# A change to a kernel

A Trainium2 kernel in raw Bass. Each change is traced through the code before it is run; then its result is given, and at the end why.

## The inputs

From the reference program:

~~~python
D_MODEL = 1024
BATCH = 1
SEQ = 512
DEPTH = 1
FOX_HEADS = 8
FOX_HEAD_DIM = 64
FOX_WIDTH = FOX_HEADS * FOX_HEAD_DIM
DIFF_HEADS = 4
DIFF_QK_DIM = 64
DIFF_V_DIM = 2 * DIFF_QK_DIM
DIFF_WIDTH = DIFF_HEADS * DIFF_V_DIM
BRANCH_WIDTH = 512
N_BRANCHES = 2
BLOCK_Q = 128
ROPE_THETA = 10000.0
NORM_EPS = 1e-6
SUBLN_EPS = 1e-5
SPLIT_SIZES = [
    FOX_WIDTH,
    FOX_WIDTH,
    FOX_WIDTH,
    FOX_HEADS,
    FOX_WIDTH,
    DIFF_HEADS * 2 * DIFF_QK_DIM,
    DIFF_HEADS * 2 * DIFF_QK_DIM,
    DIFF_WIDTH,
    DIFF_WIDTH,
    N_BRANCHES * D_MODEL,
]
N_IN = sum(SPLIT_SIZES)
SPLIT_POINTS = [int(v) for v in np.cumsum(SPLIT_SIZES)[:-1]]
MEM_LEN = 256
A_HEADS = 8
A_HEAD_DIM = 64
A_WIDTH = A_HEADS * A_HEAD_DIM
MOBA_BLOCK = 256
MOBA_TOPK = 3
Q_BLOCK = 128
G_HEADS = 4
G_WIDTH = D_MODEL - A_WIDTH
G_HEAD_V = G_WIDTH // G_HEADS
G_KEY_WIDTH = G_WIDTH // 2
G_HEAD_K = G_KEY_WIDTH // G_HEADS
G_GATE_RANK = 16
G_GATE_NORM = 16.0
G_CHUNK = 64
X_HEADS = 4
def setup_inputs(seed=0):
    out = dict(first_inputs(seed))
    for name, value in second_inputs(seed + 1).items():
        if name != "x":
            out[name + "_2"] = value
    return out
def setup_inputs(seed=0):
    import zlib
    import numpy as np
    out = dict(_drawn_inputs(seed))
    spreads = {}
    factors = {'b_gate_2': 3.925,
     'g_norm_2': 4.151,
     'norm_xattn_2': 8.0,
     'norm_mem_2': 8.0,
     'norm_mlp_2': 6.568}
    for name, (base, spread) in spreads.items():
        noise = np.random.default_rng([zlib.crc32(name.encode()), seed]).standard_normal(out[name].shape)
        drawn = base * np.exp(spread * noise) if base else spread * noise
        out[name] = __import__('jax').numpy.asarray(drawn.astype(out[name].dtype))
    for name, factor in factors.items():
        out[name] = (out[name] * factor).astype(out[name].dtype)
    return out
~~~

## The kernel

This version passes the check below. Parts that the changes do not touch are left out, as marked.

~~~python
from contextlib import ExitStack
import math
import numpy as np
import concourse.bass as bass
from concourse import mybir
F32 = mybir.dt.float32
F32R = mybir.dt.float32r
BF16 = mybir.dt.bfloat16
I32 = mybir.dt.int32
ALU = mybir.AluOpType
ACT = mybir.ActivationFunctionType
AX = mybir.AxisListType.X
P = 128
T = 512
NT = T // P
D = 1024
KT = D // P
MEM = 256
HD = 64
FF_CHUNKS = 4
# ... lines 21 to 30 left out
HALF = 1024
# ... lines 32 to 35 left out
class Plan:
# ... lines 37 to 42 left out
    def half(self, name, n=1, raw=True):
# ... lines 44 to 59 left out
    def t_halves(self, name, kind, n=1):
        for _ in range(n):
            self.group(name, kind)
            self.half(name)
# ... lines 64 to 115 left out
        self.unit, self.group, self.part, self.place = unit, group, part, place
def filling_at(attention, m):
    place = 0
# ... lines 119 to 135 left out
    return fill, head
BEHIND_LEVEL = [("ka2", 0), ("rg", 0), ("ka2", 1), ("rg", 1), ("rg", 2), ("rg", 3)]
BY_TILES = [(0, 0), (0, 1), (1, 0), (1, 1), (0, 2), (0, 3), (1, 2), (1, 3)]
# ... lines 139 to 148 stand in the diff
def make_plan():
    p = Plan()
    p.m_quarters("va", "AD")
    p.t_halves("fa", "D")
    p.t_halves("qa", "AD", 2)
    p.t_halves("ka", "AD", 2)
    p.attention("fox_pv", "AD", 32, 1, "fox")
    p.t_halves("qb", "AD", 4)
    p.t_halves("kb", "AD", 4)
    p.m_quarters("vb", "AD")
    p.attention("diff_pv", "A", 16, 1, "diff")
    p.t_halves("zb", "A")
    for _ in range(4):
        p.t_halves("gates", "A", 4)
# ... lines 163 to 169 left out
    p.t_halves("kg", "A")
    p.group("gup", "D", 2)
    p.group("bias", "D")
    p.t_halves("kg", "A")
    p.m_quarters("vg", "A")
    p.t_halves("qa2", "AD", 2)
    for name, _ in BEHIND_LEVEL:
        p.t_halves(name, "A" if name == "rg" else "AD")
    p.m_quarters("va2", "AD")
    p.attention("moba_pv", "AD", 32, 1, "moba")
    p.m_products("out2", "D", 2)
    p.t_halves("kx", "AD", 8)
    p.m_quarters("vx", "AD", 2, tiles=2)
    p.t_halves("xq", "AD", 4)
# ... lines 184 to 190 stand in the diff
S0 = {"fox": 0, "diff": 32, "moba": 64, "x": 96}
R0 = {"norm1": 0, "fox": 8, "diff": 40, "mix": 56, "moba": 64, "mem": 96, "nx": 100, "x": 108, "nmlp": 124}
H0 = {"norm1": 0, "mix": 4, "mem": 8, "nx": 10, "nmlp": 14}
# ... lines 194 to 197 left out
    half = HD // 2
# ... lines 199 to 212 left out
    def __init__(self, half=0, step=0, act=0, dve=0):
        self.half, self.step, self.act, self.dve = half, step, act, dve
HERE = Offsets()
def gate_offsets(i):
    return Offsets(half=i * 12, step=i * 16, act=i * 8, dve=i * 8)
def two_blocks_kernel(nc, a, out):
# ... lines 219 to 230 left out
    G, K_, ST, AN, DN = PLAN.groups, PLAN.kind, PLAN.group_step, PLAN.act_n, PLAN.dve_n
    U, LAST, RAW, OF_RAW = PLAN.halves, PLAN.half_last_step, PLAN.raw_of, PLAN.half_of_raw
    with ExitStack() as ctx:
# ... lines 234 to 246 left out
        def sem(name):
            return ctx.enter_context(nc.semaphore(name))
# ... lines 249 to 251 left out
        B = {}
        act8 = [P, KT, T]
        B |= region(
            [("h_hi", act8, F32R), ("h_lo", act8, F32R)],
            [("yg_hi", [P, 4, T], F32R), ("yg_lo", [P, 4, T], F32R), ("x_acc", [P, NT, D], F32)],
            [("junk3", [P, T], BF16), ("gain3", [P, D], F32)])
        B |= region(
            [("q_st", act8, F32R), ("k_hh", act8, F32R), ("k_l", act8, F32R),
             ("v_hl", [P, NT, 2 * T], F32R), ("z_b", [P, 4, T], F32)],
            [("y_hi", act8, F32R), ("y_lo", act8, F32R), ("m_hi", act8, F32R), ("m_lo", act8, F32R)],
# ... lines 262 to 264 left out
            [("pad_g", [P, 12 * T], F32), ("g_q", [P, 2, T], F32), ("g_k", [P, 2, T], F32), ("g_b", [P, 2, T], F32),
             ("g_d", [P, 2, 2, T], F32), ("g_z", [P, 2, 2, T], F32), ("g_qe", [P, 2, T], F32),
             ("g_v", [P, NT, T], F32), ("g_mask", [P, len(LEVELS) + 1, P], I32)],
# ... lines 268 to 274 stand in the diff
            [("pt_hi", [P, 2, PT_COLS], F32R), ("pt_lo", [P, 2, PT_COLS], F32R), ("p0", [P, P_COLS], F32),
             ("px", [P, P_COLS + 2 * T], F32)],
            [("x_m", [P, NT, D], F32), ("h_m", [P, 2, D], F32), ("y_m", [P, NT, D], F32)],
# ... lines 278 to 318 left out
        lin = ctx.enter_context(nc.psum_tensor("lin", [P, 4, T], F32))
# ... lines 320 to 327 left out
        lin_step = sem("lin_step")
        act_evac = sem("act_evac")
        dve_evac = sem("dve_evac")
# ... lines 331 to 396 left out
        ge_done = sem("ge_done")
        gz_done = sem("gz_done")
        mem_in_s = sem("mem_in_s")
# ... lines 400 to 410 stand in the diff
            return ap.bitcast(F32)
        def blocks(buf, slot, i):
            base = buf[:, slot, P * i:P * i + P]
# ... lines 414 to 454 left out
        def split_done(engine, u, off=HERE):
            engine.wait_ge(w_lo_s, u + 1 + off.half)
        def slot_free(engine, u, off=None):
            if u >= SLOTS:
                engine.wait_ge(lin_step, LAST[u - SLOTS] + (off or HERE).step)
        assert gate_offsets(1).half % SLOTS == 0
        def w_raw_of(u):
# ... lines 462 to 467 stand in the diff
        def down_step(it, n, part=1):
            if n == len(DOWN) - 1:
                return LAST[down_half(it, n, 1)] - 1 + part
            return LAST[down_half(it, n, part)]
        def u_block(row, col):
            return B["u_raw"][:, 4 * col:4 * col + 4, 256 * row:256 * row + 256]
        def down_bank(name, tile):
            g0 = G["mlp"][0]
            return {"z": sc[:, tile, :], "q": tr[:, tile, :], "r": lin[:, (g0 + tile) % 4, :],
                    "v": lin[:, (g0 + 2 + tile) % 4, :]}[name]
        block = ctx.enter_context(nc.Block())
        @block.sync
        def _(sp):
            def load_half(u, src, off=None):
# ... lines 482 to 484 left out
                if off is not None:
                    sp.sem_inc(w_slot_free, 1)
                k, n = src.shape[1], src.shape[2]
                dst = w_raw_of(u)[:, :].rearrange("p (k n) -> p k n", k=k)
                sp.dma_start(dst, src).then_inc(w_loaded[r % 2], 16)
            for t in range(NT):
                sp.dma_start(B["x_m"][:, t, :], x_in[:, t, :]).then_inc(x_in_s[t], 16)
            for u in range(2):
                load_half(u, source(*PLAN.half_name[u]))
            for n, name in enumerate(("lambda_q1", "lambda_k1", "lambda_q2", "lambda_k2")):
                sp.dma_start(B["lam_v"][:, n, :], a[name][0:1, :].partition_broadcast(P)).then_inc(small_in2, 16)
            with nc.allow_non_contiguous_dma(reason="one column of a few hundred bytes each"):
                sp.dma_start(b_forget[0:8, :], column("b_forget")).then_inc(small_in, 16)
                sp.dma_start(g_subln[:, :], column("g_subln")).then_inc(small_in, 16)
                sp.dma_start(b_gate[:, :], a["b_gate_2"].rearrange("l (t p) -> p (l t)", p=P)).then_inc(small_in, 16)
                sp.dma_start(g_gain[:, :], column("g_norm_2")).then_inc(small_in, 16)
            sp.dma_start(rp_table[0:32, :], a["rp_table_2"]).then_inc(small_in, 16)
            for u in range(2, U["gates"][0]):
                load_half(u, source(*PLAN.half_name[u]))
            with sp.Fori(0, 2) as i:
# ... lines 505 to 510 left out
            for u in range(U["out1"][0], U["mlp"][0]):
                load_half(u, source(*PLAN.half_name[u]))
            def load_down(it, place, part):
                if it == 0:
# ... lines 515 to 523 stand in the diff
                    .then_inc(wd_loaded[2 * place + part], 16)
# ... lines 525 to 534 stand in the diff
            sp.wait_ge(out_done, 16 * NT)
            sp.wait_ge(x1_parked, 16 * NT)
            sp.wait_ge(beta_out, 32)
        @block.gpsimd
        def _(pool):
            own = [0]
            def link(ins):
                own[0] += 1
                ins.then_inc(pool_self, 1)
# ... lines 544 to 548 left out
            def normalise(v, s, p):
                pool.wait_ge(s_rec, v + 1)
                pool.tensor_scalar(p, p, rden[:, s:s + 1], 1.0, ALU.mult, ALU.mult).then_inc(s_norm, 1)
# ... lines 552 to 579 left out
            def keys_of(name, n, c):
                pool.wait_ge(act_evac, AN[G[name][c]])
# ... lines 582 to 592 left out
            for c in range(8):
                pool.wait_ge(act_evac, AN[G["qb"][0] + c])
# ... lines 595 to 597 left out
                pool.tensor_tensor(t_b, t_b, B["rope_s"][:, :], ALU.mult).then_inc(rot_mul, 1)
# ... lines 599 to 621 left out
            for h in range(4):
                ins = pool.memset(diagonal(B["g_a"], h), 0.0)
            ins.then_inc(gla_const, 1)
# ... lines 625 to 634 left out
            for t in range(NT):
                root(N0["nx"] + t)
            for m in range(16):
# ... lines 638 to 678 stand in the diff
        def _(pe):
            def bank(g, cols=T):
                return lin[:, g % 4, 0:cols]
            def claim(g, off=HERE):
# ... lines 683 to 685 left out
                if "D" in K_[k]:
                    pe.wait_ge(dve_evac, DN[k] + off.dve)
                else:
                    pe.wait_ge(act_evac, AN[k] + off.act)
# ... lines 690 to 732 left out
            def gate_group(u, g, first, off):
                if first is not None:
                    pe.wait_ge(act_evac, AN[g - 4] + off.act)
                    pe.wait_ge(dve_evac, DN[G["gates"][0] - 1] - 3 + first + off.dve)
# ... lines 737 to 833 left out
            def heads_ready(q, k, h, place):
                pe.wait_ge(dve_evac, max(DN[G[q][h // 2]], DN[G[k][h // 2]]))
# ... lines 836 to 841 left out
            def stacked_values(g, g_v, r, h, values):
                claim(g)
                pe.wait_ge(dve_evac, DN[g_v])
# ... lines 845 to 852 left out
            def attention(name, tiles, scores, turn, values):
                for m in range(tiles + 5):
# ... lines 855 to 859 left out
                    if at is not None:
# ... lines 861 to 865 left out
                        elif phase == "xo_a":
                            if at.place == 4:
                                pe.wait_ge(dve_evac, DN[G["x_pv"][3]])
# ... lines 869 to 909 left out
            pe.wait_ge(dve_evac, DN[G["vb"][3]])
# ... lines 911 to 946 left out
            pe.wait_ge(act_evac, AN[G["glr"][0]])
# ... lines 948 to 1051 left out
            def x_scores(m):
                h, i = m // 4, m % 4
                s = S0["x"] + m
                if i == 0:
                    pe.wait_ge(dve_evac, DN[G["xq"][2 * h + 1]])
# ... lines 1057 to 1066 left out
            def x_values(h):
                pe.wait_ge(tr_lo, R0["x"] + 4 * h + 4)
                for dv in range(2):
                    g = G["x_pv"][2 * h + dv]
                    claim(g)
                    for j in range(2):
                        c = slice(256 * h + P * dv, 256 * h + P * dv + P)
                        k = slice(T * j, T * j + T)
                        mm = three(bank(g), B["xv_hi"][:, j, c], B["xv_lo"][:, j, c], B["xpt_hi"][:, h % 2, k],
# ... lines 1076 to 1078 left out
            pe.wait_ge(dve_evac, DN[G["x_pv"][7]])
# ... lines 1080 to 1083 left out
            def mlp_down(it):
                for n, product in enumerate(DOWN):
                    pe.wait_ge(u_lo_s, UP_SPLITS * it + product.splits)
                    if n == 0:
# ... lines 1088 to 1104 stand in the diff
                        for k in range(2):
                            f = 2 * part + k
                            mm = three(down_bank(product.banks, tile), B["u_hi"][:, product.side, f, c],
                                       B["u_lo"][:, product.side, f, c], wh[:, k, :], wl[:, k, :],
                                       f == 0, f == 3)
                        return mm
                    if n < len(DOWN) - 1:
                        for part in range(2):
                            split_done(pe, down_half(it, n, part))
# ... lines 1114 to 1116 left out
                    else:
                        for tile in range(2):
                            for part in range(2):
                                split_done(pe, down_half(it, n, part))
                                mm = part_of_tile(part, tile)
                            mm.then_inc(lin_step, 1)
            start_on_half("nmlp", lambda t: B["h_m3"][:, t - 2, :], [("mlp", n) for n in range(4)], (1, 2))
# ... lines 1124 to 1132 stand in the diff
        def _(act):
            own = [0]
            def link(ins):
                own[0] += 1
                ins.then_inc(act_self, 1)
# ... lines 1138 to 1140 left out
            def bank(g, cols=T):
                return lin[:, g % 4, 0:cols]
            def after_vector(g, off=HERE):
                act.wait_ge(dve_evac, DN[g] + off.dve)
# ... lines 1145 to 1152 left out
            def row(name):
                return a[name][0:1, :].partition_broadcast(P) if len(a[name].shape) == 2 else \
                    a[name].rearrange("(o d) -> o d", o=1).partition_broadcast(P)
            def square_sum(q, n, x, junk, half=0):
                if q > 0:
                    act.wait_ge(sq_done, q)
                act.activation(junk, x, ACT.Square, accum_out=sumsq[:, n, half:half + 1]).then_inc(sq_done, 1)
# ... lines 1160 to 1165 left out
            def q_hi(place, x, c, scale, heads=(0, 1)):
                for head in heads:
                    rows = slice(64 * head, 64 * head + 64)
                    ins = act.activation(queries(place, 2 * c + head)[rows], x[rows], ACT.Copy, scale=scale)
                return ins
            def k_hi(place, x, c, heads=(0, 1)):
                for head in heads:
                    rows = slice(64 * head, 64 * head + 64)
                    ins = act.activation(keys(place, 2 * c + head)[rows], x[rows], ACT.Copy)
# ... lines 1175 to 1205 left out
            def lower_half(g, tmp):
                act.activation(tmp, lin[64:128, g % 4, :], ACT.Copy).then_inc(act_evac, 1)
# ... lines 1208 to 1211 left out
            def copy_lin(g, out, scale=1.0):
                step(g)
                act.activation(out, bank(g), ACT.Copy, scale=scale).then_inc(act_evac, 1)
            def head_squares(y, sq):
                for h in range(4):
                    act.activation(sq(h), y[:, h, :], ACT.Square).then_inc(sq_t, 1)
# ... lines 1218 to 1224 left out
            def values_hi(name):
                for t in range(NT):
# ... lines 1227 to 1229 left out
                    act.activation(out, bank(g).rearrange("p (h d) -> p h d", h=8), ACT.Copy).then_inc(act_evac, 1)
# ... lines 1231 to 1251 left out
            act.wait_ge(dve_evac, DN[G["fa"][0]])
            soft_log(B["y_0"][0:8, 0, :], B["y_0"][0:8, 1, :], B["y_0"][0:8, 2, :], fa_ln)
            next_hi("fa", 0)
            def queries_hi(name, c):
                step(G[name][c])
                q_hi(place_of(name), bank(G[name][c]), c, HD ** -0.5).then_inc(act_evac, 1)
            def keys_hi(name, c):
                step(G[name][c])
                k_hi(place_of(name), bank(G[name][c]), c).then_inc(act_evac, 1)
# ... lines 1261 to 1289 left out
            def second_head_hi(names, k):
                g, c = G[names[k // 2]][2 + k % 2], 2 + k % 2
                place = place_of(names[0])
                ins = q_hi(place, bank(g), c, HD ** -0.5, (1,)) if k < 2 else k_hi(place, bank(g), c, (1,))
                ins.then_inc(act_evac, 1)
# ... lines 1295 to 1307 left out
            act.wait_ge(act_evac, AN[G["za"][3]])
# ... lines 1309 to 1311 left out
            def rope_hi_part(c):
                act.wait_ge(rope_done, c + 1)
                x = B["t_a"][:, c % 2, :]
                ins = q_hi(1, x, c, HD ** -0.5) if c < 4 else k_hi(1, x, c - 4)
                ins.then_inc(rope_hi, 1)
            for c in range(8):
# ... lines 1318 to 1321 left out
                for quarter in range(4):
                    rows = slice(32 * quarter, 32 * quarter + 32)
                    other = 32 * (quarter ^ 1)
                    ins = act.activation(B["t_b"][rows, c % 2, :], lin[other:other + 32, g % 4, :], ACT.Copy)
                ins.then_inc(act_evac, 1)
# ... lines 1327 to 1437 left out
            act.activation(B["g_lr"][0:16, :], lin[0:16, G["glr"][0] % 4, :], ACT.Copy).then_inc(act_evac, 1)
# ... lines 1439 to 1444 left out
            act.wait_ge(dve_evac, DN[G["gup"][1]])
# ... lines 1446 to 1493 left out
            act.wait_ge(act_evac, AN[G["rg"][3]])
# ... lines 1495 to 1497 left out
            for h in range(4):
                act.wait_ge(pv_done, h + 1)
                act.activation(B["g_d"][:, h // 2, h % 2, :], sum_bank(h), ACT.Square).then_inc(sq_t, 1)
# ... lines 1501 to 1552 left out
            for t in range(NT):
                for c in (2 * t, 2 * t + 1):
                    step(G["kx"][c])
                    act.activation(B["xk_hi"][:, c, :], bank(G["kx"][c], MEM), ACT.Copy).then_inc(act_evac, 1)
# ... lines 1557 to 1608 left out
            for t in range(2, 4):
                turned_tile_hi("nmlp", t, B["h_hi"])
            def down_hi(it, k):
                n, part = divmod(k, 2)
# ... lines 1613 to 1620 stand in the diff
                if k + 4 < OPS:
                    down_hi(it, k + 4)
                elif it + 1 < FF_CHUNKS:
                    split_hi(U["mlp"][8 * (it + 1) + k + 4 - OPS])
            def u_sum_hi(it, n, side, block):
                act.wait_ge(s_made, 4 * it + n + 1)
                act.activation(B["u_hi"][:, side, :, :], u_block(*block), ACT.Copy).then_inc(u_hi_s, 1)
            for it in range(FF_CHUNKS):
                for c in range(8):
                    g = G["mlp"][8 * it + c]
# ... lines 1631 to 1637 stand in the diff
                    else:
                        act.activation(B["u_hi"][:, A12:A22 + 1, c - 4, :], u.rearrange("p (r t) -> p r t", r=2),
                                       ACT.Copy).then_inc(u_hi_s, 1)
                        down_hi(it, c - 4)
                    if c == 5:
                        u_sum_hi(it, 0, S3, (0, 0))
# ... lines 1644 to 1659 stand in the diff
                x = B["x_res"][:, tile, T * half:T * half + T]
                squares[0] += 1
# ... lines 1662 to 1670 stand in the diff
        def _(dve):
            own = [0]
            def link(ins):
                own[0] += 1
                ins.then_inc(dve_self, 1)
# ... lines 1676 to 1683 left out
            def bank(g, cols=T):
                return lin[:, g % 4, 0:cols]
            def after_scalar(g, off=HERE):
                dve.wait_ge(act_evac, AN[g] + off.act)
            def variance(n, halves=1, done=var_done):
# ... lines 1689 to 1691 left out
                dve.tensor_scalar(var[:, n:n + 1], src, 1.0 / D, EPS, ALU.mult, ALU.add).then_inc(done, 1)
            def normed(name, t, out, x, gain, places=2):
# ... lines 1694 to 1697 left out
                dve.scalar_tensor_tensor(out, x, rstd[:, n:n + 1], gain, ALU.mult, ALU.mult).then_inc(h_ready, 1)
            def turned_tile_lo(name, t, hi, lo):
                for half in range(2):
# ... lines 1701 to 1703 left out
                    dve.tensor_tensor(lo[:, k, c], tr[:, r % 2, :].rearrange("p (b c) -> p b c", b=4),
                                      as_f32(hi[:, k, c]), ALU.subtract).then_inc(tr_lo, 1)
# ... lines 1706 to 1713 left out
            def k_lo(place, x, c):
                for head in range(2):
                    rows = slice(64 * head, 64 * head + 64)
                    ins = lo_part(keys_rest(place, 2 * c + head)[rows], x[rows], keys(place, 2 * c + head)[rows])
                return ins
            def queries_lo(name, c):
                after_scalar(G[name][c])
                q_lo(place_of(name), bank(G[name][c]), c, HD ** -0.5).then_inc(dve_evac, 1)
            def keys_lo(name, c):
                after_scalar(G[name][c])
                k_lo(place_of(name), bank(G[name][c]), c).then_inc(dve_evac, 1)
# ... lines 1725 to 1730 left out
            def probs_lo(r, m):
                h, i = m // 4, m % 4
                dve.wait_ge(tr_hi, r + 1)
                dve.tensor_tensor(blocks(B["pt_lo"], h % 2, i),
                                  tr[:, r % 2, 0:P * (i + 1)].rearrange("p (j c) -> p j c", c=P),
                                  as_f32(blocks(B["pt_hi"], h % 2, i)), ALU.subtract).then_inc(tr_lo, 1)
# ... lines 1737 to 1753 left out
            def stacked_out(name, tmp):
                def f(h):
                    g = G[name][h]
                    after_scalar(g)
                    dve.tensor_tensor(B["y_0"][64 * (h % 2):64 * (h % 2) + 64, h // 2, :], lin[0:64, g % 4, :],
                                      tmp[0:64, h % 2, :], ALU.add).then_inc(dve_evac, 1)
# ... lines 1760 to 1770 left out
            def values_lo(name):
                for t in range(NT):
# ... lines 1773 to 1775 left out
                    dve.tensor_tensor(v[:, :, 1, :], bank(g).rearrange("p (h d) -> p h d", h=8),
                                      as_f32(v[:, :, 0, :]), ALU.subtract).then_inc(dve_evac, 1)
            def head_norms(n, y, root, heads=range(4)):
                for h in heads:
                    dve.wait_ge(root_done, 4 * n + h + 1)
                    dve.tensor_tensor(y[:, h, :], y[:, h, :], root(h), ALU.mult).then_inc(y_norm, 1)
# ... lines 1782 to 1811 left out
            dve.tensor_reduce(lam_d[:, :], pairs[:, :, 0, :], AX, ALU.add).then_inc(lam_ready, 1)
# ... lines 1813 to 1821 left out
            dve.tensor_scalar(fx, lin[0:8, g % 4, :], b_forget[0:8, :], None, ALU.add).then_inc(dve_evac, 1)
# ... lines 1823 to 1845 left out
            dve.wait_ge(dve_evac, DN[G["fox_pv"][7]])
            dve.wait_ge(za_silu, 1)
            for c in range(4):
                y = B["y_0"][:, c, :]
                dve.tensor_tensor(y, y, B["y_1"][:, c, :], ALU.mult).then_inc(ya_gated, 1)
            dve.wait_ge(rope_in, 32)
            def rope_lo_part(c):
                dve.wait_ge(rope_hi, c + 1)
                x = B["t_a"][:, c % 2, :]
                ins = q_lo(1, x, c, HD ** -0.5) if c < 4 else k_lo(1, x, c - 4)
                ins.then_inc(rope_lo, 1)
            for c in range(8):
# ... lines 1858 to 1862 left out
                dve.tensor_tensor(x, bank(g), B["rope_c"][:, :], ALU.mult).then_inc(dve_evac, 1)
# ... lines 1864 to 2033 left out
            last = B["g_b"][:, :, P - 1:T:P].rearrange("p t (n o) -> p t n o", o=1)
            b4 = B["g_b"][:, :, :].rearrange("p t (n c) -> p t n c", c=P)
            for dt in range(2):
                ins = dve.tensor_tensor(B["g_d"][:, 0, dt, :].rearrange("p (n c) -> p n c", c=P),
# ... lines 2038 to 2045 left out
            for dt in range(2):
# ... lines 2047 to 2049 left out
                ins = dve.tensor_scalar(kx[:, 2, :], kd[:, P:2 * P], g_tail[:, dt, 2:3], None, ALU.mult)
            ins.then_inc(gz_done, 1)
# ... lines 2052 to 2097 left out
            def moba_fill(k):
# ... lines 2099 to 2106 left out
                dve.tensor_tensor(x, x, bank(G["out2g"][k - 4]), ALU.add).then_inc(dve_evac, 1)
# ... lines 2108 to 2129 left out
            def add_to_x(g, t, j, off=HERE):
                step(g, off)
                x = B["x_res"][:, t, T * j:T * j + T]
                dve.tensor_tensor(x, x, bank(g), ALU.add).then_inc(dve_evac, 1)
            def moba_part(n):
# ... lines 2135 to 2137 left out
                dve.tensor_tensor(B["x_res"][:, t, c], B["x_acc"][:, t, c], bank(g), ALU.add).then_inc(dve_evac, 1)
            dve.wait_ge(y_lo_s, 16)
            dve.wait_ge(dve_evac, DN[G["out2g"][7]])
# ... lines 2141 to 2158 left out
            for t in range(NT):
                for c in (2 * t, 2 * t + 1):
                    after_scalar(G["kx"][c])
                    lo_part(B["xk_lo"][:, c, :], bank(G["kx"][c], MEM), B["xk_hi"][:, c, :]).then_inc(dve_evac, 1)
# ... lines 2163 to 2166 left out
            for j in range(2):
                for q in range(3):
                    next_lo("vx", 4 * j + q)
                for t in range(2):
                    g, c = G["vx"][2 * j + t], slice(T * j, T * j + T)
                    after_scalar(g)
                    lo_part(B["xv_lo"][:, t, c], bank(g), B["xv_hi"][:, t, c]).then_inc(dve_evac, 1)
                next_lo("vx", 4 * j + 3)
            def x_queries_lo(c):
                g = G["xq"][c]
                after_scalar(g)
                lo_part(B["xq_lo"][:, c, :], bank(g), B["xq_hi"][:, c, :], (D // 4) ** -0.5).then_inc(dve_evac, 1)
# ... lines 2179 to 2181 left out
            def x_lo(m):
# ... lines 2183 to 2186 left out
                dve.tensor_tensor(lo, tr[:, r % 2, 0:MEM].rearrange("p (j c) -> p j c", j=2), as_f32(hi),
                                  ALU.subtract).then_inc(tr_lo, 1)
            def x_out_lo(h):
                for dv in range(2):
                    g = G["x_pv"][2 * h + dv]
                    after_scalar(g)
                    lo_part(B["h_lo"][:, 2 * h + dv, :], bank(g), B["h_hi"][:, 2 * h + dv, :]).then_inc(dve_evac, 1)
# ... lines 2194 to 2230 left out
            def down_lo(it, k):
                n, part = divmod(k, 2)
                u = down_half(it, n, part)
                dve.wait_ge(w_hi_s, u + 1)
                lo_part(w_lo[u % SLOTS][:, :], wd(DOWN[n].place, part), w_hi[u % SLOTS][:, :]).then_inc(w_lo_s, 1)
            def behind_down_lo(it, k):
                if k + 4 < OPS:
                    down_lo(it, k + 4)
                elif it + 1 < FF_CHUNKS:
                    split_lo(U["mlp"][8 * (it + 1) + k + 4 - OPS])
            def u_sum_lo(it, count, side, block):
                dve.wait_ge(u_hi_s, UP_SPLITS * it + count)
                lo_part(B["u_lo"][:, side, :, :], u_block(*block), B["u_hi"][:, side, :, :]).then_inc(u_lo_s, 1)
            def of_x(row, col):
# ... lines 2245 to 2262 stand in the diff
                        split_lo(U["mlp"][8 * it + c + 4])
                    else:
# ... lines 2265 to 2296 stand in the diff
                dve.scalar_tensor_tensor(x, x, rstd[:, r:r + 1], B["gain3"][:, :], ALU.mult, ALU.mult)\
                    .then_inc(final_ready, 1)
            dve.wait_ge(gain_in[5], 16)
# ... lines 2300 to 2323 left out
~~~

## The check

Each version is built for the chip and then run in the instruction-level simulator with its race detector on. The run must end, and the outputs must be finite and agree with the reference within bounds. A version can fail by a data race, a semaphore race, a deadlock, NaN or inf, wrong values, a read of memory that it has not written, or a refusal by the build. The simulator fills memory that was never written with NaN and refuses most reads of bytes that still belong to an earlier tile.

## Change 1, to the kernel above

~~~diff
--- before.py
+++ after.py
@@ -139,10 +139,11 @@
 class Product:
     def __init__(self, banks, side, splits, place):
         self.banks, self.side, self.splits, self.place = banks, side, splits, place
-A11, A12, A22, S1, S2, S3, S4 = range(7)
-B11, B12, B21, B22 = range(4)
+A11, A12, A22, S1, S2, S3 = range(6)
+S4 = A11
+B11, B12, B21, B22, T1 = range(5)
 DOWN = [Product("z", A11, 4, B11), Product("q", S3, 7, B12), Product("r", A12, 9, B21), Product("z", S2, 10, B11),
-        Product("v", A22, 9, B21), Product("z", S1, 11, B11), Product("q", S4, 12, B22)]
+        Product("v", A22, 9, B21), Product("z", S1, 11, T1), Product("q", S4, 12, B22)]
 OPS = 2 * len(DOWN)
 UP_SPLITS = 12
 FINAL_ORDER = [2, 3, 0, 1]
@@ -184,7 +185,7 @@
     p.attention("x_pv", "AD", 16, 2, "x")
     p.m_by_tiles("xo_b", "D")
     for _ in range(FF_CHUNKS):
-        p.t_halves("mlp", "AD", 8)
+        p.t_halves("mlp", "A", 8)
         p.seven_products("down")
     return p
 PLAN = make_plan()
@@ -268,7 +269,8 @@
             [("qk2", [P, 4, 3, 2, T], F32R), ("v_hl2", [P, NT, 2 * T], F32R), ("z_2", [P, 2, T], F32)],
             [("xq_hi", act8, F32R), ("xq_lo", act8, F32R), ("xk_hi", [P, KT, MEM], F32R),
              ("xk_lo", [P, KT, MEM], F32R), ("xv_hi", [P, 2, D], F32R), ("xv_lo", [P, 2, D], F32R)],
-            [("u_raw", act8, F32), ("u_hi", [P, 7, 4, 256], F32R), ("u_lo", [P, 7, 4, 256], F32R)],
+            [("u_raw", act8, F32), ("u_hi", [P, 6, 4, 256], F32R), ("u_lo", [P, 6, 4, 256], F32R),
+             ("wd_t1", [P, 2, HALF], F32)],
             [("pad_z", [P, 34 * T], F32), ("bias_b", [P, 4 * 256], F32R)])
         small = [P, T]
         B |= region(
@@ -400,11 +402,15 @@
         u_hi_s = sem("u_hi_s")
         u_lo_s = sem("u_lo_s")
         wd_loaded = [sem(f"wd_loaded{i}") for i in range(8)]
-        t_made = sem("t_made")
+        t1_made = sem("t1_made")
+        t2_made = [sem(f"t2_made{i}") for i in range(2)]
+        t3_made = [sem(f"t3_made{i}") for i in range(2)]
+        t4_made = [sem(f"t4_made{i}") for i in range(2)]
+        u_square = sem("u_square")
         s_made = sem("s_made")
         m1_copied = sem("m1_copied")
         down_read = sem("down_read")
-        x_added = sem("x_added")
+        partial_added = sem("partial_added")
         final_ready = sem("final_ready")
         out_done = sem("out_done")
         def as_f32(ap):
@@ -462,6 +468,8 @@
             return w_raw[RAW[u] % 2]
         def wd(place, part):
             i = 2 * place + part
+            if place == T1:
+                return B["wd_t1"][:, part, :]
             return B["wd_a"][:, i, :] if i < 2 else B["wd_b"][:, i - 2, :]
         def down_half(it, n, part):
             return U["down"][OPS * it + 2 * n + part]
@@ -515,9 +523,12 @@
                     sp.wait_ge(tr_done, R0["nmlp"] + 8)
                     sp.wait_ge(sq_done, Q0["nmlp"] + 4)
                 else:
-                    last = {B11: 5, B12: 1, B21: 4, B22: 6}[place]
+                    last = {B11: 3, B12: 1, B21: 4, B22: 6}[place]
                     split_done(sp, down_half(it - 1, last, part))
-                    sp.wait_ge(t_made, 8 * (it - 1) + 8)
+                    if place == B11:
+                        sp.wait_ge(t4_made[part], 16 * it)
+                    elif place == B12:
+                        sp.wait_ge(t2_made[part], 16 * it)
                 dst = wd(place, part).rearrange("p (k n) -> p k n", k=2)
                 row, col = divmod(place, 2)
                 sp.dma_start(dst, m_source(w_down, D * it + T * row + 256 * part, T * col))\
@@ -525,10 +536,12 @@
             for it in range(FF_CHUNKS):
                 for c in range(8):
                     load_half(U["mlp"][8 * it + c], t_source(w_up, it * D + P * c))
-                    if c >= 3:
-                        for place, part in {3: [(B12, 0)], 4: [(B22, 0), (B12, 1)], 5: [(B22, 1), (B11, 0)],
-                                            6: [(B11, 1), (B21, 0)], 7: [(B21, 1)]}[c]:
-                            load_down(it, place, part)
+                    blocks_behind = {3: [(B12, 0), (B11, 0)], 4: [(B22, 0), (B12, 1)], 5: [(B11, 1), (B22, 1)],
+                                     6: [(B21, 0)], 7: [(B21, 1)]} if it == 0 else \
+                        {0: [(B12, 0)], 1: [(B11, 0)], 2: [(B12, 1)], 3: [(B11, 1)], 4: [(B22, 0)], 5: [(B22, 1)],
+                         6: [(B21, 0)], 7: [(B21, 1)]}
+                    for place, part in blocks_behind.get(c, []):
+                        load_down(it, place, part)
             for n, t in enumerate(FINAL_ORDER):
                 sp.wait_ge(final_ready, n + 1)
                 sp.dma_start(x_out[:, t, :], B["x_res"][:, t, :]).then_inc(out_done, 16)
@@ -638,41 +651,19 @@
                 normalise(V0["x"] + m, S0["x"] + m, B["xp"][:, m % 4, :])
             for t in range(NT):
                 root(N0["nmlp"] + t)
-            def weights_sum(it, n, out, x, y, op):
+            for it in range(FF_CHUNKS):
                 for part in range(2):
-                    pool.tensor_tensor(wd(out, part), wd(x, part), wd(y, part), op).then_inc(t_made, 1)
-                    pool.wait_ge(t_made, 8 * it + 2 * n + part + 1)
-            def u_sum(it, n, out, x, y, op):
-                pool.tensor_tensor(u_block(*out), u_block(*x), u_block(*y), op).then_inc(s_made, 1)
-                pool.wait_ge(s_made, 4 * it + n + 1)
-            def add_partial(it, n, row, col, partial):
-                x = B["x_res"][:, 2 * row:2 * row + 2, T * col:T * col + T]
-                pool.tensor_tensor(x, x, B[partial][:, :, :], ALU.add).then_inc(x_added, 1)
-                pool.wait_ge(x_added, 4 * it + n + 1)
-            for it in range(FF_CHUNKS):
-                for place in (B22, B12):
-                    for part in range(2):
-                        pool.wait_ge(wd_loaded[2 * place + part], 16 * (it + 1))
-                weights_sum(it, 0, B12, B22, B12, ALU.subtract)
-                pool.wait_ge(u_lo_s, UP_SPLITS * it + 4)
-                u_sum(it, 0, (0, 0), (0, 0), (1, 0), ALU.subtract)
-                split_done(pool, down_half(it, 0, 1))
-                weights_sum(it, 1, B11, B12, B11, ALU.add)
-                pool.wait_ge(u_lo_s, UP_SPLITS * it + 9)
-                u_sum(it, 1, (1, 0), (1, 0), (1, 1), ALU.add)
-                u_sum(it, 2, (1, 1), (1, 1), (0, 0), ALU.subtract)
-                pool.wait_ge(m1_copied, 2 * it + 2)
-                add_partial(it, 0, 0, 0, "u2")
-                split_done(pool, down_half(it, 2, 1))
-                weights_sum(it, 2, B21, B21, B11, ALU.subtract)
-                u_sum(it, 3, (0, 1), (0, 1), (1, 1), ALU.subtract)
-                split_done(pool, down_half(it, 3, 1))
-                weights_sum(it, 3, B11, B22, B11, ALU.subtract)
-                pool.wait_ge(down_read, 14 * it + 6)
-                add_partial(it, 1, 1, 0, "u3")
-                add_partial(it, 2, 1, 1, "u3")
-                pool.wait_ge(down_read, 14 * it + 12)
-                add_partial(it, 3, 0, 1, "u2")
+                    pool.wait_ge(t1_made, 2 * it + part + 1)
+                    pool.wait_ge(wd_loaded[2 * B22 + part], 16 * (it + 1))
+                    pool.dma_start(wd(B12, part), wd(B22, part), accum_op=ALU.add).then_inc(t3_made[part], 16)
+                for part in range(2):
+                    pool.wait_ge(t3_made[part], 16 * (it + 1))
+                    split_done(pool, down_half(it, 0, part))
+                    pool.dma_start(wd(B11, part), wd(B12, part), accum_op=ALU.add).then_inc(t2_made[part], 16)
+                for part in range(2):
+                    pool.wait_ge(t2_made[part], 16 * (it + 1))
+                    split_done(pool, down_half(it, 2, part))
+                    pool.dma_start(wd(B21, part), wd(B11, part), accum_op=ALU.add).then_inc(t4_made[part], 16)
             for n in range(NT):
                 root(N0["final"] + n)
         @block.tensor
@@ -1088,17 +1079,18 @@
                         if it == 0:
                             pe.wait_ge(s_exp, S0["x"] + 16)
                         else:
-                            pe.wait_ge(down_read, 14 * (it - 1) + 12)
+                            pe.wait_ge(down_read, 16 * (it - 1) + 14)
                     elif n == 1 and it > 0:
-                        pe.wait_ge(down_read, 14 * it)
+                        pe.wait_ge(down_read, 16 * it)
                     elif n == 2:
-                        pe.wait_ge(dve_evac, DN[G["mlp"][8 * it + 7]])
+                        pe.wait_ge(act_evac, AN[G["mlp"][8 * it + 7]])
                     elif n == 3:
                         pe.wait_ge(m1_copied, 2 * it + 2)
+                        pe.wait_ge(down_read, 16 * it + 2)
                     elif n == 5:
-                        pe.wait_ge(down_read, 14 * it + 4)
+                        pe.wait_ge(down_read, 16 * it + 6)
                     elif n == 6:
-                        pe.wait_ge(down_read, 14 * it + 6)
+                        pe.wait_ge(down_read, 16 * it + 8)
                     def part_of_tile(part, tile):
                         wh, wl = slots(down_half(it, n, part), 2)
                         c = slice(P * tile, P * tile + P)
@@ -1124,9 +1116,9 @@
             for it in range(FF_CHUNKS):
                 for c in range(4 if it == 0 else 0, 8):
                     if it > 0 and c == 0:
-                        pe.wait_ge(down_read, 14 * (it - 1) + 2)
+                        pe.wait_ge(down_read, 16 * (it - 1) + 4)
                     if it > 0 and c == 2:
-                        pe.wait_ge(down_read, 14 * (it - 1) + 8)
+                        pe.wait_ge(down_read, 16 * (it - 1) + 10)
                     t_groups("mlp", 8 * it + c, 8 * it + c + 1, hh, hl)
                 mlp_down(it)
         @block.scalar
@@ -1613,8 +1605,10 @@
                 u, place = down_half(it, n, part), DOWN[n].place
                 if n in (0, 2, 6):
                     act.wait_ge(wd_loaded[2 * place + part], 16 * (it + 1))
+                elif n == 5:
+                    act.wait_ge(t1_made, 2 * it + part + 1)
                 else:
-                    act.wait_ge(t_made, 8 * it + 2 * {1: 0, 3: 1, 4: 2, 5: 3}[n] + part + 1)
+                    act.wait_ge({1: t3_made, 3: t2_made, 4: t4_made}[n][part], 16 * (it + 1))
                 slot_free(act, u)
                 act.activation(w_hi[u % SLOTS][:, :], wd(place, part), ACT.Copy).then_inc(w_hi_s, 1)
             def behind_down_hi(it, k):
@@ -1631,7 +1625,9 @@
                     u = B["u_raw"][:, c, :]
                     step(g)
                     act.activation(u, bank(g), ACT.Relu).then_inc(act_evac, 1)
-                    after_vector(g)
+                    act.wait_ge(act_evac, AN[g])
+                    act.activation(u, u, ACT.Square).then_inc(u_square, 1)
+                    act.wait_ge(u_square, 8 * it + c + 1)
                     if c < 4:
                         act.activation(B["u_hi"][:, A11, c, :], u[:, 0:256], ACT.Copy).then_inc(u_hi_s, 1)
                         split_hi(U["mlp"][8 * it + c + 4])
@@ -1644,16 +1640,15 @@
                 for k in range(OPS):
                     behind_down_hi(it, k)
                     if k == 1:
+                        if it > 0:
+                            act.wait_ge(partial_added, 6 * it)
                         for tile in range(2):
                             act.wait_ge(lin_step, down_step(it, 0))
-                            if it > 0:
-                                act.wait_ge(x_added, 4 * it)
                             act.activation(B["u2"][:, tile, :], down_bank("z", tile), ACT.Copy).then_inc(m1_copied, 1)
+                        u_sum_hi(it, 2, S2, (1, 1))
                     elif k == 2:
-                        u_sum_hi(it, 2, S2, (1, 1))
+                        u_sum_hi(it, 1, S1, (1, 0))
                     elif k == 4:
-                        u_sum_hi(it, 1, S1, (1, 0))
-                    elif k == 6:
                         u_sum_hi(it, 3, S4, (0, 1))
             squares = [0]
             def final_square(tile, half):
@@ -1662,9 +1657,9 @@
                 square_sum(Q0["final"] + squares[0] - 1, N0["final"] + FINAL_ORDER.index(tile), x, B["junk3"][:, :], half)
             act.wait_ge(lin_step, ST[G["mlp"][8 * FF_CHUNKS - 1]])
             load(B["gain3"][:, :], row("norm_final_2"), gain_in[5])
-            last = 14 * (FF_CHUNKS - 1)
-            for tile, half, read in ((0, 0, 1), (1, 0, 2), (2, 0, 7), (3, 0, 8), (2, 1, 9), (3, 1, 10), (0, 1, 13),
-                                     (1, 1, 14)):
+            last = 16 * (FF_CHUNKS - 1)
+            for tile, half, read in ((0, 0, 3), (1, 0, 4), (2, 0, 9), (3, 0, 10), (2, 1, 11), (3, 1, 12), (0, 1, 15),
+                                     (1, 1, 16)):
                 act.wait_ge(down_read, last + read)
                 final_square(tile, half)
         @block.vector
@@ -2245,18 +2240,37 @@
                 return lambda tile: B["x_res"][:, 2 * row + tile, T * col:T * col + T]
             def partial(name):
                 return lambda tile: B[name][:, tile, :]
-            def add_down(it, n, out, x, read=0):
+            def add_down(it, n, out, x, read=0, op=ALU.add):
                 for tile in range(2):
                     dve.wait_ge(lin_step, down_step(it, n, tile if n == len(DOWN) - 1 else 1))
                     if read:
-                        dve.wait_ge(down_read, 14 * it + read + tile)
-                    dve.tensor_tensor(out(tile), x(tile), down_bank(DOWN[n].banks, tile), ALU.add)                        .then_inc(down_read, 1)
+                        dve.wait_ge(down_read, 16 * it + read + tile)
+                    dve.tensor_tensor(out(tile), x(tile), down_bank(DOWN[n].banks, tile), op).then_inc(down_read, 1)
+            def add_partial(it, row, col, name, op, read):
+                for tile in range(2):
+                    x = of_x(row, col)(tile)
+                    dve.wait_ge(down_read, 16 * it + read + tile)
+                    dve.tensor_tensor(x, x, B[name][:, tile, :], op).then_inc(partial_added, 1)
+            def late_partials(it, n, last=False):
+                if n == 0:
+                    add_partial(it, 1, 1, "u3", ALU.add, 7 if last else 11)
+                else:
+                    add_partial(it, 0, 1, "u2", ALU.subtract, 13 if last else 15)
+            def t1_sum(it, part):
+                dve.wait_ge(wd_loaded[2 * B11 + part], 16 * (it + 1))
+                dve.wait_ge(wd_loaded[2 * B12 + part], 16 * (it + 1))
+                if it > 0:
+                    split_done(dve, down_half(it - 1, 5, part))
+                dve.tensor_tensor(wd(T1, part), wd(B11, part), wd(B12, part), ALU.add).then_inc(t1_made, 1)
+            def u_sum(it, n, out, x, y, op):
+                dve.wait_ge(u_lo_s, UP_SPLITS * it + (5 if n == 0 else 9))
+                if n > 0:
+                    dve.wait_ge(s_made, 4 * it + n)
+                dve.tensor_tensor(u_block(*out), u_block(*x), u_block(*y), op).then_inc(s_made, 1)
             for it in range(FF_CHUNKS):
+                last = it == FF_CHUNKS - 1
                 for c in range(8):
-                    g = G["mlp"][8 * it + c]
                     u = B["u_raw"][:, c, :]
-                    after_scalar(g)
-                    dve.scalar_tensor_tensor(u, bank(g), 0.0, u, ALU.max, ALU.mult).then_inc(dve_evac, 1)
                     dve.wait_ge(u_hi_s, UP_SPLITS * it + c + 1 + (c >= 6))
                     if c < 4:
                         lo_part(B["u_lo"][:, A11, c, :], u[:, 0:256], B["u_hi"][:, A11, c, :]).then_inc(u_lo_s, 1)
@@ -2265,32 +2279,52 @@
                         lo_part(B["u_lo"][:, A12:A22 + 1, c - 4, :], u.rearrange("p (r t) -> p r t", r=2),
                                 B["u_hi"][:, A12:A22 + 1, c - 4, :]).then_inc(u_lo_s, 1)
                         down_lo(it, c - 4)
-                    if c == 5:
+                    if c in ((2, 4) if it == 0 else (1, 2)):
+                        t1_sum(it, (c - 1) // 2 if it == 0 else c - 1)
+                    if it > 0 and c in (3, 5):
+                        late_partials(it - 1, c // 5)
+                    if c == 4:
+                        u_sum(it, 0, (0, 0), (0, 0), (1, 0), ALU.add)
+                    elif c == 5:
                         u_sum_lo(it, 7, S3, (0, 0))
+                    elif c == 7:
+                        u_sum(it, 1, (1, 0), (1, 0), (1, 1), ALU.subtract)
+                        u_sum(it, 2, (1, 1), (0, 0), (1, 1), ALU.subtract)
                 for k in range(OPS):
-                    if k == 5:
-                        dve.wait_ge(x_added, 4 * it + 1)
-                        add_down(it, 2, of_x(0, 0), of_x(0, 0))
+                    if k == 4:
+                        add_down(it, 0, of_x(0, 0), of_x(0, 0))
+                    elif k == 6:
+                        add_down(it, 2, of_x(0, 0), of_x(0, 0), 1)
                     elif k == 7:
-                        add_down(it, 3, partial("u2"), partial("u2"))
-                        add_down(it, 1, partial("u3"), partial("u2"), 3)
+                        add_down(it, 3, partial("u2"), partial("u2"), op=ALU.subtract)
+                        add_down(it, 1, partial("u3"), partial("u2"), 5)
                     elif k == 9:
-                        dve.wait_ge(x_added, 4 * it + 2)
+                        dve.wait_ge(partial_added, 6 * it + 2)
                         add_down(it, 4, of_x(1, 0), of_x(1, 0))
                     elif k == 11:
-                        dve.wait_ge(x_added, 4 * it + 3)
+                        if last:
+                            dve.wait_ge(partial_added, 6 * it + 4)
                         add_down(it, 5, of_x(1, 1), of_x(1, 1))
                         add_down(it, 5, partial("u2"), partial("u2"))
                     elif k == 13:
-                        dve.wait_ge(x_added, 4 * it + 4)
-                        add_down(it, 6, of_x(0, 1), of_x(0, 1))
+                        if last:
+                            dve.wait_ge(partial_added, 6 * it + 6)
+                        add_down(it, 6, of_x(0, 1), of_x(0, 1), op=ALU.subtract)
                     behind_down_lo(it, k)
-                    if k == 2:
+                    if k == 1:
+                        u_sum(it, 3, (0, 1), (1, 1), (0, 1), ALU.subtract)
+                    elif k == 2:
                         u_sum_lo(it, 10, S2, (1, 1))
-                    elif k == 4:
+                    elif k == 3:
                         u_sum_lo(it, 11, S1, (1, 0))
-                    elif k == 6:
+                    elif k == 5:
                         u_sum_lo(it, 12, S4, (0, 1))
+                    elif k == 7:
+                        add_partial(it, 1, 0, "u3", ALU.subtract, 7)
+                    if last and k == 8:
+                        late_partials(it, 0, True)
+                    elif last and k == 11:
+                        late_partials(it, 1, True)
             def final_norm(n):
                 r, x = N0["final"] + n, B["x_res"][:, FINAL_ORDER[n], :]
                 dve.wait_ge(rstd_done, r + 1)
~~~

### Trace

1. Hunks in the diff's order.
- `Product`/`DOWN`: `S4 = A11` (six u slots); new place `T1`, used by product 5.
- Plan: mlp groups become "A", so `DN` no longer counts them.
- Region: `u_hi`/`u_lo` shrink to 6 slots; `wd_t1` is added.
- Semaphores: `t1_made`, pairs `t2_made`, `t3_made`, `t4_made`, `u_square`; `partial_added` replaces `x_added`.
- `wd`: the T1 case.
- Sync: reload waits and the load order.
- Pool: elementwise sums become three pairs of accumulating DMAs.
- PE: `down_read` counts go from 14 to 16 per chunk; product 2 waits on `act_evac`.
- Act: Relu then Square; S2, S1 and S4 splits at k=1, 2, 4.
- DVE: t1 sums, u sums, partial adds, signs.

2. Space. Old: 16 + 28 + 28 = 72 KiB. New: 16 + 24 + 24 + 8 = 72 KiB. `wd_t1` lies at 64–72 KiB, past the 64 KiB of x-attention buffers, over the older `z_2` and `bias_b` range. Its first writer is `t1_sum(0, 0)`, which waits on `wd_loaded`; that load waits on `tr_done` of nmlp, far after those buffers' use. `u_lo` now overlaps `xk_lo`/`xv`. Its first write follows an mlp matmul, and the Trainium skill's TensorE page says matmuls complete in program order, so the x-attention reads are over.

3. Algebra. New weights: T1=B11+B12, T3=B12+B22, T2=B11+B12+B22, T4=B21+T2. New sides: S3=A11+A21, S1=A21−A22, S2=S3−A22, S4=S2−A12. With M0=A11·B11:
- u2 = M0 − S2·T2 and u3 = u2 + S3·T3.
- C11 = M0 + A12·B21, by the adds of products 0 and 2.
- C21 = A22·T4 − u3. The A21 part: u2 contributes −A21·T2 and S3·T3 contributes +A21·T3, so −u3 leaves A21·(T2−T3) = A21·B11. The A22 part: A22·T4 − A22·T2 = A22·B21. The A11 part: B11 − T2 + T3 = 0. Correct.
- C22 = u3 + S1·T1. A21: −T2+T3+T1 = B12; A22: T2−T1 = B22; A11: 0. Correct.
- C12 = −(u2 + S1·T1) − S4·B22. A11: −B11+T2−B22 = B12; A12: +B22; A21: T2−T1−B22 = 0; A22: −T2+T1+B22 = 0. Correct.
The ops match: subtract for product 3 into u2, for product 6, for u3 into (1,0) and for u2 into (0,1).

4. Does S4 overwrite A11 while product 0 reads it? Act at k=1 waits `lin_step` of product 0, and S4's hi is at k=4. DVE's `add_down(it, 0)` at k=4 waits for the same product, and S4's lo is at k=5. In the next chunk, A11 hi follows `step(g)` of a matmul issued after product 6. Closed.

5. u sums. DVE at c=4 waits `u_lo_s` 12it+5, so A11 and its hi reads are done, and makes `s_made` 4it+1. Act at c=5 takes S3, making `u_hi_s` 7. At c=7 DVE waits 9, then `s_made` 1 and 2 for sums 1 and 2. Sum 3 at k=1 waits 3. Act takes S2 (needs 3, count 10), S1 (11), S4 (12); DVE lo counts 10, 11, 12 match. Product splits 10, 11, 12 match too. The in-place Square waits `act_evac` AN[g], and the copy waits `u_square` 8it+c+1, so Act orders itself by semaphores.

6. `down_read` per chunk: product 0 gives 1–2, product 2 3–4, product 3 5–6, product 1 7–8, product 4 9–10, product 5 11–12 and 13–14, product 6 15–16. PE: z reuse at 2, 6 and 14; q reuse at 8 and 16; r banks at 4; v banks at 10. The final squares use 3, 4, 9, 10, 11, 12, 15, 16. All agree.

7. `partial_added`: (1,0) gives 6it+1..2, (1,1) 3..4, (0,1) 5..6. In early chunks the last two pairs run at c=3 and c=5 of the next chunk, waiting 11+tile and 15+tile of the previous one. Act waits 6it before rewriting u2, so the late reads are covered; through `m1_copied`, PE and `lin_step` that order also returns to DVE for u3 and x_res. In the last chunk (it=3) k=8 and k=11 precede the waits 22 at k=11 and 24 at k=13: 18+2=20 at k=7, 22 at k=8, 24 at k=11. Counts hold.

8. Do Act and DVE read the z bank together? The Trainium skill's PSUM page makes even two reads a collision. Act copies z at k=1; DVE reads z at k=4. Before that, DVE's `u_sum_lo(it, 10, ...)` at k=2 waits `u_hi_s`, whose tenth increment Act issues after both copies, and the page gives ScalarE a strict FIFO. DVE is therefore behind the copies. PE rewrites z only after `m1_copied` 2it+2 and `down_read` 16it+2.

9. Accumulating DMAs. They go on the Pool queue with fp32 on both sides and [128, 1024] SBUF views; the skill's DMA page requires SWDGE for accumulation. It also warns that a write landing between an accumulate's read and write is lost.
- T3 writes B12: waits `t1_made` (DVE has read B11 and B12, both loaded) and B22's load.
- T2 writes B11: waits `t3_made` and the product 0 split, whose lo implies hi has read.
- T4 writes B21: waits `t2_made` and the product 2 split, which needed B21's load.
Parts 0 and 1 have separate bytes and semaphores. Each semaphore carries one DMA at a time: the next chunk's T4, for instance, is behind a B11 reload that waited `t4_made`.

10. Reloads. B11 waits the product 3 split and `t4_made[part]` ≥ 16it; B12 the product 1 split and `t2_made[part]`; B21 the product 4 split. B22's other reader is the T3 DMA; B22 waits the product 6 split, made after product 1's hi, which waited `t3_made`. T1 reuse waits `split_done(dve, down_half(it - 1, 5, part))`. Closed.

11. Deadlock at chunk 0. Sync loads B12/B11 part 0 after half 3, B22 part 0 and B12 part 1 after half 4, B11 part 1 and B22 part 1 after half 5. DVE's t1 sums at c=2 and c=4 need only those. Act's half 2 at c=6 needs T3 part 0, half 3 at c=7 part 1; both are reachable without later Act work.

12. Middle chunk. Sync loads B12 p0, B11 p0, B12 p1, B11 p1 after halves 0–3, whose raw slots free as the earlier chunk splits through k=11; the reload waits are products 1 and 3, plus T2 and T4, for part 1 already past. The lines of `load_half` that free raw slots are partly left out, but w_raw has two.

13. Down loop, taking four slots (the constant is left out). Product 3 needs `down_read` 2 (DVE k=4) and S2 lo (DVE k=2, behind half 6, which needs T2). T2 needs T3 and product 0's splits only. DVE's half 10 at k=6 needs product 3, reachable. Half 8 needs T4, which needs product 2's splits made at k=0 and 1. Product 5 needs 6 (DVE k=7), product 6 needs 8 (k=7). DVE's k=9, 11 and 13 adds follow. No cycle. The semaphore total cannot be formed; growth is seven.

14. Weighing: signs, counts, slot reuse and bank sharing all close. The riskiest new access is the in-place accumulate into B11 and B12 beside DVE's reads, closed by `pool.wait_ge(t1_made, 2 * it + part + 1)` and the later `t3_made`/split waits. Residual doubt lies in unseen uses of the mlp `DN` counts and in the build's handling of accumulating SBUF-to-SBUF DMAs. The forecast is a pass.

Verdict before the run: it passes the check (chance of passing: 82 in 100).

### Result

The version passed the check. It also gave the right result on a Trainium2 chip.

## Why change 1 passed

A near version failed with a data race:

~~~text
RaceCondition: Single-core race (core 0)
READ(x_res) without proper synchronization with prior op WRITE(x_res) which is DVE instruction #918, but this READ is only synchronized with DVE instructions through #916.
Prior Instruction I-11900 : DVE TensorTensor wait:S[down_read]>=7 out=[dt.float32@x_res_set+2048:[[4096, 128], [1, 512]]] in=[dt.float32@x_res_set+2048:[[4096, 128], [1, 512]], dt.float32@u3_set:[[1024, 128], [1, 512]]] op=AluOpType.subtract 
[cut]
~~~

From that version to this one (the hunks that bear on the fault; 3 others are left out):

~~~diff
--- before.py
+++ after.py
@@ -2251,11 +2251,10 @@
                     x = of_x(row, col)(tile)
                     dve.wait_ge(down_read, 16 * it + read + tile)
-                    ins = dve.tensor_tensor(x, x, B[name][:, tile, :], op)
-                return ins
-            def late_partials(it, n):
+                    dve.tensor_tensor(x, x, B[name][:, tile, :], op).then_inc(partial_added, 1)
+            def late_partials(it, n, last=False):
                 if n == 0:
-                    add_partial(it, 1, 1, "u3", ALU.add, 7)
+                    add_partial(it, 1, 1, "u3", ALU.add, 7 if last else 11)
                 else:
-                    add_partial(it, 0, 1, "u2", ALU.subtract, 13).then_inc(late_added, 1)
+                    add_partial(it, 0, 1, "u2", ALU.subtract, 13 if last else 15)
             def t1_sum(it, part):
                 dve.wait_ge(wd_loaded[2 * B11 + part], 16 * (it + 1))
@@ -2301,9 +2300,14 @@
                         add_down(it, 1, partial("u3"), partial("u2"), 5)
                     elif k == 9:
+                        dve.wait_ge(partial_added, 6 * it + 2)
                         add_down(it, 4, of_x(1, 0), of_x(1, 0))
                     elif k == 11:
+                        if last:
+                            dve.wait_ge(partial_added, 6 * it + 4)
                         add_down(it, 5, of_x(1, 1), of_x(1, 1))
                         add_down(it, 5, partial("u2"), partial("u2"))
                     elif k == 13:
+                        if last:
+                            dve.wait_ge(partial_added, 6 * it + 6)
                         add_down(it, 6, of_x(0, 1), of_x(0, 1), op=ALU.subtract)
                     behind_down_lo(it, k)
~~~

The easiest place to break is the x_res block (1,0), now updated twice by Vector. At k=7 `add_partial(it, 1, 0, "u3", ALU.subtract, 7)` writes it. At k=9 `add_down(it, 4, of_x(1, 0), of_x(1, 0))` reads it. In the kernel before the change Pool made the first update and `dve.wait_ge(x_added, 4 * it + 2)` ordered the second.

The near version's partial carried no increment and k=9 had no wait. Its message names the write, DVE #918: wait `down_read` >= 7, subtract of u3, offset 2048, which is tile 2, columns 0 to 511, in chunk 0. The reader is cut off. In the printed order the next instruction that reads those bytes is the k=9 add, which had no wait on this write.

The passing version adds `.then_inc(partial_added, 1)` and `dve.wait_ge(partial_added, 6 * it + 2)`. After the two (1,0) updates of chunk `it` the count is 6it+2, so the wait covers both.

In the last chunk the late partials come before the adds of products 5 and 6, so waits of 6it+4 = 22 and 6it+6 = 24 guard those adds. In earlier chunks those partials follow their products and wait for `down_read` 11 or 15 plus tile.

The rule is on the Trainium skill's VectorE page: the DRAIN does not make a same-engine read-after-write safe; a semaphore does.

The trace in hindsight. The forecast was right. Step 7 carries it: its counts 6it+1..2, 3..4 and 5..6, and 20, 22 and 24 in chunk 3, recount correctly. It quotes the waits of 22 and 24 but passes over the one at k=9, `dve.wait_ge(partial_added, 6 * it + 2)`, which is one of the lines the near version lacked. Step 14 named the accumulating DMAs as the riskiest access, so the Vector read-after-write on x_res was covered only in part.

Steps 12 and 13 rested on left-out lines: the freeing of raw slots, and a slot count taken as four. The pass settles the doubts about unseen `DN` uses and about the build accepting accumulating SBUF-to-SBUF DMAs; the chip run, reported separately, also gave the right result.

To carry over. When a change moves one of two in-place updates onto the engine that makes the other, check that the second is ordered after the first, by a wait that covers it or by an explicit drain: on VectorE, program order does not make the read safe.
